# A change to a kernel

A Trainium2 kernel in Tile. Each change is traced through the code before it is run; then its result is given, and at the end why.

## The inputs

From the reference program:

~~~python
D_MODEL = 1024
BATCH = 1
SEQ = 1024
DEPTH = 1
CHUNK = 64
Q_BLOCK = 128
EPS = 1e-6
MLSTM_HEADS = 4
MLSTM_HD = D_MODEL // MLSTM_HEADS
MLSTM_W = MLSTM_HEADS * MLSTM_HD
CONV_K = 4
DIFF_HEADS = 8
DIFF_HD = D_MODEL // (2 * DIFF_HEADS)
DIFF_W = DIFF_HEADS * 2 * DIFF_HD
RET_HEADS = 4
RET_HD = D_MODEL // RET_HEADS
RET_W = RET_HEADS * RET_HD
FFN_HIDDEN = -(-8 * D_MODEL // (3 * 256)) * 256
IN_SIZES = (MLSTM_W, MLSTM_W, MLSTM_W, MLSTM_W, MLSTM_HEADS, MLSTM_HEADS,
            DIFF_W, DIFF_W, DIFF_W,
            RET_W, RET_W, RET_W, RET_W,
            3 * D_MODEL)
N_IN = sum(IN_SIZES)
kernel_name = "hybrid_mlstm_diffattn_retention_block"
_drawn_inputs = setup_inputs
def setup_inputs(seed: int = 0) -> dict:
    key = jax.random.key(seed)
    ks = jax.random.split(key, 16)
    f32 = jnp.float32
    def nrm(kk, shape, scale):
        return jax.random.normal(kk, shape, f32) * scale
    x = nrm(ks[0], (BATCH, SEQ, D_MODEL), 1.0)
    norm_gains = 1.0 + nrm(ks[1], (DEPTH, 4, D_MODEL), 0.05)
    w_in = nrm(ks[2], (DEPTH, D_MODEL, N_IN), D_MODEL ** -0.5)
    mlstm_conv = nrm(ks[3], (DEPTH, CONV_K, 2 * MLSTM_W), CONV_K ** -0.5)
    f_bias = jnp.broadcast_to(jnp.linspace(3.0, 6.0, MLSTM_HEADS, dtype=f32), (DEPTH, MLSTM_HEADS))
    i_bias = jnp.zeros((DEPTH, MLSTM_HEADS), f32)
    mlstm_gate_bias = jnp.stack([i_bias, f_bias], axis=1) + nrm(ks[4], (DEPTH, 2, MLSTM_HEADS), 0.1)
    diff_lambda = nrm(ks[5], (DEPTH, 4, DIFF_HD), 0.1)
    diff_subln = 1.0 + nrm(ks[6], (DEPTH, 2 * DIFF_HD), 0.05)
    w_mlstm_out = nrm(ks[7], (DEPTH, MLSTM_W, D_MODEL), MLSTM_W ** -0.5)
    w_diff_out = nrm(ks[8], (DEPTH, DIFF_W, D_MODEL), DIFF_W ** -0.5)
    w_ret_out = nrm(ks[9], (DEPTH, RET_W, D_MODEL), RET_W ** -0.5)
    w_out = nrm(ks[10], (DEPTH, D_MODEL, D_MODEL), D_MODEL ** -0.5)
    w_ffn_in = nrm(ks[11], (DEPTH, D_MODEL, 2 * FFN_HIDDEN), D_MODEL ** -0.5)
    w_ffn_out = nrm(ks[12], (DEPTH, FFN_HIDDEN, D_MODEL), FFN_HIDDEN ** -0.5)
    return {"x": x, "norm_gains": norm_gains, "w_in": w_in, "mlstm_conv": mlstm_conv,
            "mlstm_gate_bias": mlstm_gate_bias, "diff_lambda": diff_lambda,
            "diff_subln": diff_subln, "w_mlstm_out": w_mlstm_out, "w_diff_out": w_diff_out,
            "w_ret_out": w_ret_out, "w_out": w_out, "w_ffn_in": w_ffn_in,
            "w_ffn_out": w_ffn_out}
def setup_inputs(seed=0):
    import zlib
    import numpy as np
    out = dict(_drawn_inputs(seed))
    spreads = {}
    factors = {}
    for name, (base, spread) in spreads.items():
        noise = np.random.default_rng([zlib.crc32(name.encode()), seed]).standard_normal(out[name].shape)
        drawn = base * np.exp(spread * noise) if base else spread * noise
        out[name] = __import__('jax').numpy.asarray(drawn.astype(out[name].dtype))
    for name, factor in factors.items():
        out[name] = (out[name] * factor).astype(out[name].dtype)
    return out
~~~

## The kernel

This version passes the check below. Parts that the changes do not touch are left out, as marked.

~~~python
import math
from contextlib import ExitStack
import concourse.bass as bass
import concourse.tile as tile
from concourse import mybir
from concourse._compat import with_exitstack
F32 = mybir.dt.float32
F32R = mybir.dt.float32r
BF16 = mybir.dt.bfloat16
AF = mybir.ActivationFunctionType
ALU = mybir.AluOpType
AX = mybir.AxisListType
P = 128
D = 1024
S = 1024
NT = S // P
KT = D // P
HALF = 512
EPS = 1e-6
MH = 4
HD = 256
DH = 8
FF = 2816
FB = FF // P
NEG = -1e30
C_MQ, C_MK, C_MV, C_MO = 0, 1024, 2048, 3072
C_IF = 4096
C_DQ, C_DK, C_DV = 4104, 5128, 6152
C_RQ, C_RK, C_RV, C_RG = 7176, 8200, 9224, 10248
C_G = 11272
N_T, N_WS, N_W, N_D, N_H = 32, 4, 5, 4, 14
@with_exitstack
def trunk(ctx: ExitStack, tc: tile.TileContext, x, norm_gains, w_in, mlstm_conv, mlstm_gate_bias,
# ... lines 34 to 39 left out
    const = ctx.enter_context(tc.tile_pool(name="const", bufs=1))
    pool = ctx.enter_context(tc.tile_pool(name="pool", bufs=2))
    dram = ctx.enter_context(tc.tile_pool(name="dram", bufs=1, space=bass.MemoryType.DRAM))
    psp = ctx.enter_context(tc.tile_pool(name="psp", bufs=8, space=bass.MemoryType.PSUM))
    counter = [0]
    def nm(s):
        counter[0] += 1
        return f"{s}_{counter[0]}"
    def big(shape, dtype=F32, name="t"):
        return pool.tile(shape, dtype, tag="T", bufs=N_T, name=nm(name))
    def small(shape, tag, dtype=F32, bufs=2):
        return pool.tile(shape, dtype, tag=tag, bufs=bufs, name=nm(tag))
    def psum(dense=False):
        return psp.tile([P, HALF], F32, tag="d" if dense else "m", bufs=N_D if dense else 8 - N_D, name=nm("ps"))
    ident = const.tile([P, P], F32, name="ident")
    tri = const.tile([P, P], F32, name="tri")
    retc = const.tile([P, 3 * MH], F32, name="retc")
    gbias = const.tile([P, 2 * MH], F32, name="gbias")
    expo = const.tile([P, 8], F32, name="expo")
    nc.gpsimd.memset(expo, -0.5)
    def gain(i):
        g = big([P, D], name=f"gain{i}")
        nc.scalar.dma_start(g, norm_gains[0, i:i + 1, :].broadcast_to([P, D]))
        return g
    b_dram = [dram.tile([D, S], F32, name=f"branch{i}") for i in range(3)]
    g_dram = [dram.tile([D, S], F32, name=f"gate{i}") for i in range(3)]
    y_dram = dram.tile([D, S], F32, name="y_dram")
    m_dram = dram.tile([MH, P, 8, S], F32, name="m_dram")
    r_dram = dram.tile([MH, P, 8, S], F32, name="r_dram")
    qk_dram = dram.tile([DH, 2, 2, P, S], F32, name="qk_dram")
    dv_dram = dram.tile([S, D], F32, name="dv_dram")
    x2_dram = dram.tile([S, D], F32, name="x2_dram")
    rows_dram = dram.tile([2, MH, S], F32, name="rows_dram")
    def halfs(sh):
        return slice(sh * HALF, (sh + 1) * HALF)
    def half_tile(shape=(P, HALF), dtype=F32):
        return pool.tile(list(shape), dtype, tag="s2k", bufs=N_H, name=nm("s2k"))
    def parts_tile(shape):
        return tuple(pool.tile(list(shape), F32R, tag=t, bufs=N_W, name=nm(t)) for t in ("wh", "wl"))
    def split_sbuf(hi, lo, src):
        nc.scalar.copy(hi, src)
        nc.vector.tensor_sub(lo, src, hi.bitcast(F32))
    def mm3(ps, lhs, rhs, start, stop, more=False):
        (lh, ll), (rh, rl) = lhs, rhs
        nc.tensor.matmul(ps, lh, rh, start=start, stop=False, skip_group_check=more)
        nc.tensor.matmul(ps, lh, rl, start=False, stop=False, skip_group_check=more)
        nc.tensor.matmul(ps, ll, rh, start=False, stop=stop, skip_group_check=more)
    class Act:
        def __init__(self, name):
            self.hi = [[None] * (KT // 2) for _ in range(2)]
            self.lo = [[None] * (KT // 2) for _ in range(2)]
            self.name = name
        def slot(self, sh, kt):
            kp = kt // 2
            if self.hi[sh][kp] is None:
                self.hi[sh][kp] = big([P, 2, HALF], F32R, self.name + "h")
                self.lo[sh][kp] = big([P, 2, HALF], F32R, self.name + "l")
            return self.hi[sh][kp][:, kt % 2, :], self.lo[sh][kp][:, kt % 2, :]
        def tile(self, kt, st):
            h, l = self.slot(st // 4, kt)
            c = slice((st % 4) * P, (st % 4 + 1) * P)
            return h[:, c], l[:, c]
    class Block:
        def __init__(self, specs, run, own=False):
            self.specs, self.run, self.own = specs, run, own
            self.stage = self.w = None
        def load(self):
            if self.stage is None:
                self.stage = []
                for src, shape in self.specs:
                    t = big(shape, F32, "ws") if self.own else pool.tile(shape, F32, tag="ws", bufs=N_WS, name=nm("ws"))
                    nc.sync.dma_start(t, src)
                    self.stage.append(t)
        def split(self):
            self.load()
            if self.w is None:
                self.w = []
                for t, (_, (p, nk, n)) in zip(self.stage, self.specs):
                    if self.own:
                        hi, lo = big([p, nk, n], F32R, "wh"), big([p, nk, n], F32R, "wl")
                        split_sbuf(hi, lo, t)
                        self.w.append([(hi[:, k, :], lo[:, k, :]) for k in range(nk)])
                        continue
                    steps = []
                    for k in range(0, nk, nk // 2):
                        hi, lo = parts_tile([p, nk // 2, n])
                        split_sbuf(hi, lo, t[:, k:k + nk // 2, :])
                        steps += [(hi[:, i, :], lo[:, i, :]) for i in range(nk // 2)]
                    self.w.append(steps)
                self.stage = ()
# ... lines 130 to 149 left out
    def cols_of(w, c, n=P, k0=0, nk=KT):
        return w[k0 * P:(k0 + nk) * P, c:c + n].rearrange("(k p) c -> p k c", p=P), [P, nk, n]
    def proj_half(act, w, sh, evac):
        ps = psum(True)
        for kt in range(KT):
            mm3(ps, w[kt], act.slot(sh, kt), kt == 0, kt == KT - 1)
            if kt == 3:
                yield
        evac(ps, sh)
        yield
    def rsqrt(dst, ss, scale, tag):
        t = small([P, 1], tag + "v", bufs=4)
        nc.vector.tensor_scalar(t, ss, scale, EPS, op0=ALU.mult, op1=ALU.add)
        nc.gpsimd.tensor_tensor(dst, t, expo[:, 0:1], op=ALU.pow)
    def square_sum(src, n, tag):
        junk = small([P, n], "junk", BF16 if n > HALF else F32, bufs=1)
        ss = small([P, 1], tag + "s", bufs=4)
        nc.scalar.activation(junk, src, AF.Square, accum_out=ss)
        return ss
    def norm_factor(src):
        ss = square_sum(src, D, "x")
        rstd = small([P, 1], "xr", bufs=4)
        rsqrt(rstd, ss, 1.0 / D, "x")
        return rstd
    ROLES = ("A11", "A12", "A22", "S1", "S2", "S3", "S4")
    class Seven:
        def __init__(self):
            self.parts = {}
        def slot(self, role, q):
            if (role, q // 2) not in self.parts:
                self.parts[role, q // 2] = big([P, 2, HALF], F32R, role + "h"), big([P, 2, HALF], F32R, role + "l")
            return tuple(t[:, q % 2, :] for t in self.parts[role, q // 2])
        def put(self, role, i, src):
            self.slot(role, 2 * i)
            split_sbuf(*self.parts[role, i], src)
        def drop(self, role):
            for i in range(2):
                self.parts.pop((role, i))
    def turned(src, sh, g, seven, xs):
        for kt in range(KT) if sh == 0 else (4, 5, 0, 1, 6, 7, 2, 3):
            ps = psum()
            for i in range(4):
                nc.tensor.transpose(ps[:, i * P:(i + 1) * P], src[i][:, kt * P:(kt + 1) * P], ident)
            col = pcol[:, g + kt:g + kt + 1]
            role, q = "A" + str(sh + 1) + str(kt // 4 + 1), kt % 4
            if (role, q // 2) not in xs:
                xs[role, q // 2] = big([P, 2, HALF], name="hx")
            x = xs[role, q // 2][:, q % 2, :]
            if role == "A21":
                nc.scalar.activation(x, ps, AF.Copy, scale=col)
            else:
                h, l = seven.slot(role, q)
                nc.scalar.activation(h, ps, AF.Copy, scale=col)
                if kt % 2:
                    nc.vector.scalar_tensor_tensor(l, ps, col, h.bitcast(F32), op0=ALU.mult, op1=ALU.subtract)
                    nc.scalar.activation(x, ps, AF.Copy, scale=col)
                else:
                    nc.vector.tensor_scalar(x, ps, col, None, op0=ALU.mult)
                    nc.vector.tensor_sub(l, x, h.bitcast(F32))
            yield
    def left_sums(seven, xs):
        for role, dst, op, x, y in (("S1", "A22", ALU.add, "A21", "A22"), ("S2", "A22", ALU.subtract, "A22", "A11"),
                                    ("S3", "A21", ALU.subtract, "A11", "A21"), ("S4", "A12", ALU.subtract, "A12", "A22")):
            for i in range(2):
                nc.vector.tensor_tensor(xs[dst, i], xs[x, i], xs[y, i], op=op)
            for i in range(2):
                seven.put(role, i, xs[dst, i])
            yield
        xs.clear()
    LO, HI = slice(0, 4), slice(4, 8)
    class Unit:
        def __init__(self, seven, w, cols, evac, own=False):
            self.seven, self.src, self.cols, self.evac, self.own = seven, w, cols, evac, own
            self.w, self.raw, self.eng = {}, [None, None], nc.vector
        def load(self, u):
            self.raw[u] = big([P, KT, P], name="ws") if self.own else pool.tile([P, KT, P], F32, tag="ws", bufs=N_WS, name=nm("ws"))
            nc.sync.dma_start(self.raw[u], cols_of(self.src, self.cols[u])[0])
        def split(self, *roles):
            (b11, b21), (b12, b22) = ((t[:, LO, :], t[:, HI, :]) for t in self.raw)
            sub = {"T1": (b12, b12, b11), "T2": (b12, b22, b12), "T3": (b11, b12, b11), "T4": (b12, b21, b12)}
            for r in roles:
                if r in sub:
                    src = sub[r][0]
                    self.eng.tensor_tensor(*sub[r], op=ALU.subtract)
                else:
                    src = {"B11": b11, "B21": b21, "B22": b22}[r]
                self.w[r] = parts_tile([P, 4, P])
                split_sbuf(*self.w[r], src)
        def product(self, ps, right, left, more):
            wh, wl = self.w.pop(right)
            for q in range(4):
                mm3(ps, (wh[:, q, :], wl[:, q, :]), self.seven.slot(left, q), q == 0 and not more, q == 3, more)
        def kept(self, ps):
            t = half_tile()
            nc.scalar.copy(t, ps)
            return t
        def p1(self):
            self.x = psum(True)
            self.product(self.x, "B11", "A11", False)
            self.a = self.kept(self.x)
        def p2(self, dense=True):
            z = psum(dense)
            self.product(z, "B21", "A12", False)
            self.evac(0, 0, z, self.a)
        def p6(self):
            self.product(self.x, "T2", "S2", True)
            self.b = self.kept(self.x)
        def p5(self, dense=True):
            self.y = psum(dense)
            self.product(self.y, "T1", "S1", False)
            self.e = self.kept(self.y)
        def p7(self):
            self.product(self.x, "T3", "S3", True)
            self.evac(1, 1, self.x, self.e)
        def p3(self):
            self.product(self.y, "B22", "S4", True)
            self.evac(1, 0, self.y, self.b)
        def p4(self):
            self.product(self.x, "T4", "A22", True)
            self.evac(0, 1, self.x, None)
            self.x = self.y = self.a = self.b = self.e = None
    def steady(units):
        chain = list(units) + [None]
        for i in range(2):
            chain[0].load(i)
        chain[0].split("B11", "B21", "T1", "T2")
        for u, after in zip(chain, chain[1:]):
            yield from follow(u, after)
    def follow(u, after):
# ... lines 279 to 293 left out
        yield
        u.p7()
        if after is not None:
            after.split("B21")
        yield
        u.p3()
        if after is not None:
            after.split("T1")
        yield
        u.p4()
        if after is not None:
            after.split("T2")
        yield
    def begin(units, seven, xs, turns):
        a, b, c = units
        for u in units:
            u.eng = nc.gpsimd
        a.p1()
        a.p2(False)
        b.load(0)
        b.load(1)
        b.split("B11", "B21")
        for _ in range(3):
            next(turns, None)
        b.p1()
        b.p2(False)
        for _ in range(2):
            next(turns, None)
        c.load(0)
        c.load(1)
        c.split("B11", "B21")
        for _ in range(2):
            next(turns, None)
        c.p1()
        c.p2(False)
        for _ in turns:
            pass
        sums = left_sums(seven, xs)
        for u in units:
            u.split("T1")
        next(sums)
        for u in units:
            u.p5(False)
            u.split("T2")
        next(sums)
        for u in units:
            u.p6()
            u.split("T3")
        next(sums)
        for u in units:
            u.p7()
            u.split("B22")
        next(sums)
        for u in units:
            u.p3()
            u.split("T4")
        for u in units:
            u.p4()
    def total(ps, part):
        if part is None:
            part = half_tile()
            nc.scalar.copy(part, ps)
        else:
            nc.vector.tensor_add(part, ps, part)
        return part
    def stored(dst, func=None):
        def evac(j, sh, ps, part):
            if part is None:
                part = half_tile()
                nc.scalar.activation(part, ps, func or AF.Copy)
            else:
                nc.vector.tensor_add(part, ps, part)
                if func is not None:
                    nc.scalar.activation(part, part, func)
            nc.sync.dma_start(dst(j)[:, halfs(sh)], part)
        return evac
    def convolved(dst, blk):
        raw = {}
# ... lines 372 to 384 left out
        def evac(j, sh, ps, part):
            t = raw[j, sh] = half_tile([P, HALF + 3])
            if part is None:
                nc.scalar.copy(t[:, 3:], ps)
            else:
                nc.vector.tensor_add(t[:, 3:], ps, part)
            if sh == 0:
                conv(j, 0)
            if (j, 0) in raw and (j, 1) in raw:
                conv(j, 1)
                del raw[j, 0], raw[j, 1]
        return evac
    def diff_parts(hd):
        up = 0.125 * 2.0 ** (8 * (hd + 1) // DH)
        def evac(j, sh, ps, part):
            src = ps if part is None else total(ps, part)
            scale = up if j == 1 else 1.0
            h, l = half_tile(dtype=F32R), half_tile(dtype=F32R)
            nc.scalar.activation(h, src, AF.Copy, scale=scale)
            nc.vector.scalar_tensor_tensor(l, src, scale, h.bitcast(F32), op0=ALU.mult, op1=ALU.subtract)
            for i, t in enumerate((h, l)):
                nc.sync.dma_start(qk_dram[hd, 1 - j, i][:, halfs(sh)], t.bitcast(F32))
        return evac
    def diff_values(hp):
        def evac(j, sh, ps, part):
            t = total(ps, part)
            tr = psum()
            for i in range(4):
                nc.tensor.transpose(tr[:, i * P:(i + 1) * P], t[:, i * P:(i + 1) * P], ident)
            v = half_tile()
            nc.scalar.copy(v, tr)
            c = (hp * 2 + j) * P
            nc.sync.dma_start(dv_dram[halfs(sh), c:c + P].rearrange("(i p) e -> p i e", p=P), v.rearrange("p (i e) -> p i e", i=4))
        return evac
    u_col = const.tile([P, NT, MH], F32, name="u_col")
    em_col = const.tile([P, NT, MH], F32, name="em_col")
    gc = const.tile([P, NT, 2 * MH], F32, name="gc")
    pcol = const.tile([P, 88], F32, name="pcol")
    sub_col = const.tile([P, 1], F32, name="sub_col")
    neg_lam = const.tile([P, 1], F32, name="neg_lam")
    lam_init = 0.8 - 0.6 * math.exp(0.0)
    def gate_products():
        raw = half_tile([P, 12, 2 * MH])
# ... lines 428 to 433 left out
        for sh, terms in enumerate(((("A11", 0), ("A12", 4)), (("S1", 0), ("A22", 8)))):
# ... lines 435 to 482 left out
        for sh in range(2):
# ... lines 484 to 494 left out
        for sh in range(2):
            nc.vector.tensor_tensor_scan(brow[:, halfs(sh)], reset, lf[:, halfs(sh)], 0.0, op0=ALU.mult, op1=ALU.add)
        def chunks(t):
            return t.rearrange("h (c l) -> h c l", l=P)
# ... lines 499 to 515 left out
        for sh in range(2):
# ... lines 517 to 524 left out
    VA = HD + 2
    def chunk_of(src, u):
        t = u["ch"] = big([P, 8, P], name="ch")
        c = u["c"]
        nc.sync.dma_start(t, src[u["hd"]][:, :, c * P:(c + 1) * P])
    def natural(ch, i):
        ps = psum()
        for j in range(2):
            nc.tensor.transpose(ps[:, j * P:(j + 1) * P], ch[:, i + j, :], ident)
        return ps[:, :HD]
    def natural_k(ch, scale):
        ps = natural(ch, 2)
        kw = half_tile([P, 2, HD], F32R)
        nc.scalar.activation(kw[:, 0, :], ps, AF.Copy, scale=scale)
        nc.vector.scalar_tensor_tensor(kw[:, 1, :], ps, scale, kw[:, 0, :].bitcast(F32), op0=ALU.mult, op1=ALU.subtract)
        return kw
    def natural_v(ch, ones):
        ps = natural(ch, 6)
        t = half_tile([P, 2, VA if ones else HD], F32R)
        if ones:
            nc.gpsimd.memset(t[:, 0, HD:HD + 1].bitcast(F32), 1.0)
            nc.gpsimd.memset(t[:, 0, HD + 1:VA].bitcast(F32), 0.0)
            nc.gpsimd.memset(t[:, 1, HD:VA].bitcast(F32), 0.0)
        split_sbuf(t[:, 0, :HD], t[:, 1, :HD], ps)
        return t
    def both(t):
        return t[:, 0], t[:, 1]
    def cols_at(t, a, b):
        return t[0][:, a:b], t[1][:, a:b]
    def chunk_products(u, d, n):
        num = psum()
        v = both(u["v"])
        mm3(num[:, :n], cols_at(u["w"], 0, P), v, True, u["c"] == 0)
        if u["c"] > 0:
            for j in range(2):
                st = tuple(t[:, j, :] for t in d["parts"])
                mm3(num[:, :n], cols_at(u["w"], P + j * P, 2 * P + j * P), st, False, j == 1)
        return num
    def scores_t(ch):
        ps = psum()
        for j in range(2):
            nc.tensor.matmul(ps[:, :P], ch[:, 2 + j, :], ch[:, j, :], start=j == 0, stop=j == 1)
        return ps[:, :P]
    def finish_chunk(u, spill):
        ps = psum()
        for j in range(2):
            nc.tensor.transpose(ps[:, j * P:(j + 1) * P], u["hn"][:, j * P:(j + 1) * P], ident)
        t = half_tile([P, 2, P])
        nc.vector.tensor_mul(t, ps[:, :HD].rearrange("p (j l) -> p j l", j=2), u["ch"][:, 4:6, :])
        c, hd = u["c"], u["hd"]
        nc.sync.dma_start(spill[hd * HD:(hd + 1) * HD, c * P:(c + 1) * P].rearrange("(j p) s -> p j s", p=P), t)
    def split_state(d):
        d["parts"] = half_tile([P, 2, d["st"].shape[2]], F32R), half_tile([P, 2, d["st"].shape[2]], F32R)
        split_sbuf(*d["parts"], d["st"])
    ml = [{} for _ in range(MH)]
    def mlstm_core():
# ... lines 581 to 637 left out
        def end(u):
            finish_chunk(u, b_dram[0])
            if u["c"] == NT - 1:
                ml[u["hd"]].clear()
        yield from pipelined(m_dram, 0, start, middle, end)
    def pipelined(src, first, start, middle, end):
        units = [dict(hd=hd, c=c) for hd in range(MH) for c in range(NT)]
        before = None
# ... lines 646 to 660 left out
    def diff_load(hd, sh, d):
        d["q", sh] = big([P, 2, HALF], F32R, "dq")
        d["k", sh] = [big([P, 2, HALF], F32R, "dk") for _ in range(2)]
        for i in range(2):
            q, k = (qk_dram[hd, j, i][:, halfs(sh)].rearrange("(c p) s -> p c s", c=2) for j in range(2))
            for a in range(2):
                nc.sync.dma_start(d["k", sh][i][64 * a:64 * a + 64].bitcast(F32), k)
            nc.sync.dma_start(d["q", sh][64 * i:64 * i + 64].bitcast(F32), q)
    def diff_load_v(hd, d):
        d["v"] = big([P, NT, P], name="dv")
        nc.sync.dma_start(d["v"], dv_dram[:, hd * P:(hd + 1) * P].rearrange("(t p) e -> p t e", p=P))
    diff_qk = [{} for _ in range(DH)]
    def half_cols(c):
        return slice((c % 4) * P, (c % 4 + 1) * P)
    def diff_core():
        ndist = dist[0]
        def scores(u):
            hd, qb = u["hd"], u["qb"]
            d = diff_qk[hd]
            slope = 2.0 ** (-8.0 * (hd + 1) / DH)
            kend = (qb + 1) * P
            off = S - kend
            parts = [(0, min(kend, HALF))] + ([(HALF, kend)] if kend > HALF else [])
            last = len(parts) - 1
            sb = u["sb"] = [big([P, kend], name="sb") if kend > HALF else half_tile([P, kend]) for _ in range(2)]
            mx = small([P, 2, 2], "mx", bufs=4)
            sm = u["sm"] = small([P, 2], "sm", bufs=4)
            for c in range(2):
                for n, (a, b) in enumerate(parts):
                    ps = psum()
                    for i in range(2):
                        nc.tensor.matmul(ps[:, :b - a], d["q", qb // 4][:, c, half_cols(qb)], d["k", n][i][:, c, :b - a],
                                         start=i == 0, stop=i == 1)
                    nc.vector.tensor_tensor_reduce(out=sb[c][:, a:b], in0=ps[:, :b - a], in1=ndist[:, off + a:off + b], scale=1.0,
                                                   scalar=-3.0e38 if n == 0 else mx[:, c, 0:1], op0=ALU.add, op1=ALU.max,
                                                   accum_out=mx[:, c, n:n + 1])
                nmx = small([P, 1], "nmx", bufs=4)
                nc.vector.tensor_scalar(nmx, mx[:, c, last:last + 1], -slope, None, op0=ALU.mult)
                nc.scalar.activation(sb[c], sb[c], AF.Exp, bias=nmx, scale=slope, accum_out=sm[:, c:c + 1])
        def weights(u):
            sb, sm = u["sb"], u["sm"]
            u["rec"] = small([P, 2], "rec", bufs=4)
            nc.vector.reciprocal(u["rec"], sm)
            rat = small([P, 1], "rat", bufs=4)
            nc.vector.tensor_scalar(rat, u["rec"][:, 1:2], sm[:, 0:1], neg_lam, op0=ALU.mult, op1=ALU.mult)
            nc.vector.scalar_tensor_tensor(sb[0], sb[1], rat, sb[0], op0=ALU.mult, op1=ALU.add)
        def turn(u):
            qb = u["qb"]
            u["at"] = []
            for g in range((qb + 4) // 4):
                n = min(4, qb + 1 - g * 4)
                ps = psum()
                for i in range(n):
                    kb = g * 4 + i
                    nc.tensor.transpose(ps[:, i * P:(i + 1) * P], u["sb"][0][:, kb * P:(kb + 1) * P], ident)
                at = half_tile()
                (nc.scalar.copy if g == 0 else nc.vector.tensor_copy)(at[:, :n * P], ps[:, :n * P])
                u["at"].append(at)
        def values(u):
            hd, qb = u["hd"], u["qb"]
            v = diff_qk[hd]["v"]
            o_ps = psum()
            for kb in range(qb + 1):
                nc.tensor.matmul(o_ps[:, :P], u["at"][kb // 4][:, half_cols(kb)], v[:, kb, :],
                                 start=kb == 0, stop=kb == qb)
            r1 = u["rec"][:, 0:1]
            ss = square_sum(o_ps[:, :P], P, "d")
            nc.vector.tensor_scalar(ss, ss, r1, r1, op0=ALU.mult, op1=ALU.mult)
            fac = small([P, 1], "dfac", bufs=4)
            rsqrt(fac, ss, 1.0 / P, "d")
            hn = u["hn"] = small([P, HD], "hk", bufs=2)
            nc.vector.tensor_scalar(hn[:, :P], o_ps[:, :P], fac, r1, op0=ALU.mult, op1=ALU.mult)
        out = {}
        def finish(u):
            hd, qb = u["hd"], u["qb"]
            sh = qb // 4
            if qb % 4 == 3:
                out["t"] = half_tile()
            ps = psum()
            nc.tensor.transpose(ps[:, :P], u["hn"][:, :P], ident)
            nc.scalar.activation(out["t"][:, half_cols(qb)], ps[:, :P], AF.Copy, scale=sub_col)
            if qb % 4 == 0:
                nc.sync.dma_start(b_dram[1][hd * P:(hd + 1) * P, halfs(sh)], out["t"])
        units = [dict(hd=hd, qb=qb) for hd in range(DH) for qb in reversed(range(NT))]
# ... lines 745 to 749 left out
        for n, u in enumerate(units):
            hd, qb = u["hd"], u["qb"]
            later = units[n + 2] if n + 2 < len(units) else None
            if hd + 1 < DH:
                if qb == 4:
                    diff_load(hd + 1, 1, diff_qk[hd + 1])
                if qb == 3:
                    diff_load(hd + 1, 0, diff_qk[hd + 1])
                    diff_load_v(hd + 1, diff_qk[hd + 1])
            turn(u)
            if later is not None:
                scores(later)
            if n > 0:
                finish(units[n - 1])
            w = qb + 3
            yield w
            if n + 1 < len(units):
                weights(units[n + 1])
            values(u)
            if qb == 0:
                diff_qk[hd].clear()
            yield w
        finish(units[-1])
    rt = [{} for _ in range(MH)]
    def ret_core():
        retm = half_tile([P, MH, P])
        nc.scalar.dma_start(retm, c_ret)
        def start(u):
            hd, c = u["hd"], u["c"]
            d = rt[hd]
            ch = u["ch"]
            s_ps = scores_t(ch)
            if c < NT - 1:
                u["kw"] = natural_k(ch, retc[:, hd:hd + 1])
            u["v"] = natural_v(ch, False)
            n = 3 * P if c > 0 else P
            w = half_tile([P, n])
            nc.vector.tensor_mul(w[:, :P], s_ps, retm[:, hd, :])
            if c > 0:
                nc.vector.tensor_copy(w[:, P:].rearrange("p (j l) -> p j l", j=2), ch[:, 0:2, :])
            u["w"] = half_tile([P, n], F32R), half_tile([P, n], F32R)
            split_sbuf(*u["w"], w)
        def middle(u):
            hd, c = u["hd"], u["c"]
            d = rt[hd]
            num = chunk_products(u, d, HD)
            ss = square_sum(num[:, :HD], HD, "r")
            t = small([P, 1], "rv1", bufs=4)
            nc.vector.tensor_scalar(t, ss, retc[:, 2 * MH + hd:2 * MH + hd + 1], EPS, op0=ALU.mult, op1=ALU.add)
            fac = small([P, 1], "rfac", bufs=4)
            nc.gpsimd.tensor_tensor(fac, t, expo[:, 0:1], op=ALU.pow)
            if c < NT - 1:
                kv = psum()
                for j in range(2):
                    mm3(kv[:, j * HD:(j + 1) * HD], cols_at(both(u["kw"]), j * P, (j + 1) * P), both(u["v"]), True, True)
                kv = kv.rearrange("p (j e) -> p j e", j=2)
                if c == 0:
                    d["st"] = small([P, 2, HD], "st", bufs=1)
                    nc.vector.tensor_copy(d["st"], kv)
                else:
                    nc.vector.scalar_tensor_tensor(d["st"], d["st"], (1.0 - 2.0 ** (-5.0 - hd)) ** P, kv, op0=ALU.mult, op1=ALU.add)
                split_state(d)
            nc.vector.tensor_mul(fac, fac, retc[:, MH + hd:MH + hd + 1])
            u["hn"] = small([P, HD], "hk", bufs=2)
            nc.scalar.activation(u["hn"], num[:, :HD], AF.Copy, scale=fac)
        def end(u):
            finish_chunk(u, b_dram[2])
            if u["c"] == NT - 1:
                rt[u["hd"]].clear()
        yield from pipelined(r_dram, 4 * MH, start, middle, end)
    bT = [Act("b") for _ in range(3)]
    yT = Act("y")
    BRANCHES = (0, 2, 1)
    def load_branch(b, sh):
        for kt in range(KT):
            t = half_tile()
            nc.sync.dma_start(t, b_dram[b][kt * P:(kt + 1) * P, halfs(sh)])
            h, l = bT[b].slot(sh, kt)
            split_sbuf(h, l, t)
            if kt % 2:
                yield
    def beside(run, side, n):
        for _ in run:
            for _ in range(n):
                next(side, None)
            yield
        for _ in side:
            pass
    def merge_blocks(n):
        b = BRANCHES[n]
        def half(o, sh, w):
            rows = slice(o * P, (o + 1) * P)
            g, y = half_tile(), None
            nc.sync.dma_start(g, g_dram[b][rows, halfs(sh)])
            if n > 0:
                y = half_tile()
                nc.sync.dma_start(y, y_dram[rows, halfs(sh)])
            def evac(ps, sh):
                nc.vector.tensor_mul(g, ps, g)
                if n > 0:
                    nc.gpsimd.tensor_tensor(g, g, y, op=ALU.add)
                if n < 2:
                    nc.sync.dma_start(y_dram[rows, halfs(sh)], g)
                else:
                    h, l = yT.slot(sh, o)
                    split_sbuf(h, l, g)
            return proj_half(bT[b], w, sh, evac)
        def two(w, o, sides):
            for sh in range(2):
                steps = (s for j in range(2) for s in half(o + j, sh, w[j]))
                yield from beside(steps, sides[sh], 1)
        def one(o):
            def run(w):
                for sh in range(2):
                    yield from half(o, sh, w[0])
            return run
        def cols(o):
            return cols_of(w_branch[b], o * P)
        nothing = iter(())
        out = [Block([cols(0), cols(1)], lambda w: two(w, 0, (load_branch(b, 1), nothing)))]
        out += [Block([cols(o)], one(o)) for o in range(2, KT - 2)]
        side = load_branch(BRANCHES[n + 1], 0) if n < 2 else nothing
        out.append(Block([cols(KT - 2), cols(KT - 1)], lambda w: two(w, KT - 2, (nothing, side))))
        return out
    z = [[None] * 4 for _ in range(2)]
    gains = {}
    def norm_steps(sh, i):
        st = sh * 4 + i
        t = z[sh][i]
        xt = big([P, D], name="xr")
        nc.sync.dma_start(xt, x[st * P:(st + 1) * P, :])
        rstd = norm_factor(t)
        yield
        nc.vector.scalar_tensor_tensor(t, t, rstd, gains[1], op0=ALU.mult, op1=ALU.mult)
        nc.vector.tensor_add(xt, xt, t)
        nc.sync.dma_start(x2_dram[st * P:(st + 1) * P, :], xt)
        rstd = norm_factor(xt)
        yield
        nc.scalar.activation(t, xt, AF.Copy, scale=rstd)
    def out_blocks():
        acc = {}
        turns = {sh: turned(z[sh], sh, 80, h2, h2x) for sh in range(2)}
        def run_of(sh, ch, kp):
            def run(w):
                if sh == 0 and ch == 0 and kp == 0:
                    gains[1] = gain(1)
                if kp == 0:
                    acc["ps"] = [psum(ch == 0) for _ in range(4)]
                for i in range(4):
                    for a in range(2):
                        kt = kp * 2 + a
                        mm3(acc["ps"][i], yT.tile(kt, sh * 4 + i), w[0][a], kt == 0, kt == KT - 1)
                    if i % 2:
                        yield
                if sh == 1 and kp == KT // 2 - 1:
                    for _ in range(2):
                        next(turns[0], None)
                if kp == KT // 2 - 1:
                    for i in range(4):
                        if ch == 0:
                            z[sh][i] = big([P, D], name="z")
                        (nc.scalar.copy if i % 2 else nc.vector.tensor_copy)(z[sh][i][:, halfs(ch)], acc["ps"][i])
                    if ch == 1:
                        steps = [norm_steps(sh, i) for i in range(4)]
                        for _ in range(3):
                            for g in steps:
                                next(g, None)
            return run
        def run_last(w):
            before = []
            ups[0].load(0)
            ups[0].load(1)
            for i in range(4):
                ps = psum(True)
                for kt in range(KT):
                    mm3(ps, yT.tile(kt, 4 + i), w[kt // 2][kt % 2], kt == 0, kt == KT - 1)
                    if kt == 3:
                        next(turns[0], None)
                        for g in before:
                            next(g, None)
                        yield
                next(turns[0], None)
                nc.scalar.copy(z[1][i][:, halfs(1)], ps)
                for g in before:
                    next(g, None)
                before = before[-1:] + [norm_steps(1, i)]
                next(before[-1])
                yield
            for _ in turns[0]:
                pass
            z[0][:] = [None] * 4
            ups[0].split("B11", "B21")
            for _ in range(2):
                for g in before:
                    next(g, None)
        out = [Block([cols_of(w_out, ch * HALF, HALF, kp * 2, 2)], run_of(sh, ch, kp))
               for sh, ch in ((0, 0), (0, 1), (1, 0)) for kp in range(KT // 2)]
        out.append(Block([cols_of(w_out, HALF, HALF, kp * 2, 2) for kp in range(KT // 2)], run_last, own=True))
        return out, turns[1]
    NP = FB // 2
    hid = {r: dram.tile([NP, P, HALF], F32, name=f"hid_{r}") for r in ROLES}
    h2 = Seven()
    h2x = {}
    def gated():
# ... lines 954 to 967 left out
        return evac, h
    def up(blk, own=False):
        evac, h = gated()
        u = Unit(h2, w_ffn_in, (blk * P, FF + blk * P), evac, own)
        u.blk, u.h = blk, h
        return u
    def keep(role, p, t):
        nc.sync.dma_start(hid[role][p], t)
    def keep_hidden(first, second):
# ... lines 977 to 991 left out
    def feed_forward(second):
        keep_hidden(*ups[:2])
        last = 7 * (FB - 3)
        for n, _ in enumerate(steady(ups[3:])):
            if n in (last - 8, last - 3):
                next(second)
            if n % 14 == 6:
                keep_hidden(*ups[n // 7 + 2:n // 7 + 4])
        for r in ROLES:
            h2.drop(r)
    def down():
        f = [None] * NT
        w = []
        def load(p):
            w.append([big([P, D], name="wd") for _ in range(2)])
            for i in range(2):
                nc.sync.dma_start(w[p][i], w_ffn_out[(2 * p + i) * P:(2 * p + i + 1) * P, :])
        def right(role, p):
            b11, b12, b21, b22 = (w[p][i][:, halfs(ch)] for i in range(2) for ch in range(2))
            if role == "B11":
# ... lines 1012 to 1030 left out
        def load_left(n):
            while len(left) < min(n, len(order)):
                role_l, role_r, p = order[len(left)]
                if role_r == "B11":
                    load(p)
                t = half_tile()
                nc.sync.dma_start(t, hid[role_l][p])
                left.append(t)
        def make(n):
            while len(ready) < min(n, len(order)):
                k = len(ready)
                _, role_r, p = order[k]
                load_left(k + 1)
                o = [parts_tile([P, HALF]) for _ in range(2)]
                split_sbuf(*o[0], left[k])
                split_sbuf(*o[1], right(role_r, p))
                left[k] = None
                ready.append(o)
        done = [0]
        def operands():
            k = done[0]
            make(k + 1)
            load_left(k + 4)
            done[0] += 1
            o, ready[k] = ready[k], None
            return o
# ... lines 1057 to 1060 left out
        def step(ps, o, j, first, last, more):
            mm3(ps, cols_at(o[0], j * P, (j + 1) * P), o[1], first and not more, last, more)
        def product(ps, more):
            for p in range(NP):
                o = operands()
                for j in range(4):
                    step(ps[j], o, j, p == 0, p == NP - 1, more)
        def finish(st, xt, s2):
            ss = small([P, 1], "xs", bufs=4)
            nc.vector.tensor_add(ss, s2[:, 0:1], s2[:, 1:2])
            rstd = small([P, 1], "xr", bufs=4)
            rsqrt(rstd, ss, 1.0 / D, "x")
            for ch in range(2):
                cs = halfs(ch)
                nc.vector.scalar_tensor_tensor(f[st][:, cs], f[st][:, cs], rstd, gains[3][:, cs], op0=ALU.mult, op1=ALU.mult)
                nc.vector.tensor_add(xt[:, cs], xt[:, cs], f[st][:, cs])
                nc.sync.dma_start(out[st * P:(st + 1) * P, cs], xt[:, cs])
        def squares(st, ch, s2, src=None):
            junk = small([P, HALF], "junk", bufs=1)
            nc.scalar.activation(junk, f[st][:, halfs(ch)] if src is None else src, AF.Square, accum_out=s2[:, ch:ch + 1])
        def x2_of(st):
            xt = big([P, D], name="x2")
            nc.sync.dma_start(xt, x2_dram[st * P:(st + 1) * P, :])
            return xt
# ... lines 1085 to 1090 left out
        py = [psum() for _ in range(4)]
# ... lines 1092 to 1131 left out
    hT, hx = Seven(), {}
    def of(cols, evac, own=False):
        return Unit(hT, w_in, cols, evac, own)
    def head(dst, cols, kinds, hd):
        for i, (c, evac) in enumerate(zip(cols, kinds)):
            c += hd * HD
            yield of((c, c + P), evac(lambda j, i=i: dst[hd][:, 2 * i + j, :], hd))
    units = []
# ... lines 1140 to 1156 left out
    ups = [up(i, own=i == 2) for i in range(FB)]
    units[2].own = True
# ... lines 1159 to 1163 left out
        for i, _ in enumerate(steady(units[3:])):
# ... lines 1165 to 1181 left out
    def need(n):
        while made[0] < n:
            next(dense)
    merges = [b for n in range(3) for b in merge_blocks(n)]
    more, turns = out_blocks()
    def everything():
        yield from projections()
        yield from stream(merges + more)
    dense = everything()
    nc.scalar.dma_start(ident, c_ident)
    hn = []
    def load_x(n):
        for _ in range(n):
            st = len(hn)
            xt = big([P, D], name="x")
            nc.sync.dma_start(xt, x[st * P:(st + 1) * P, :])
            hn.append(xt)
    def normed(st):
        rstd = norm_factor(hn[st])
        nc.vector.tensor_scalar(hn[st], hn[st], rstd, None, op0=ALU.mult)
    load_x(4)
    units[0].load(0)
    units[0].load(1)
    nc.scalar.activation(expo[:, 1:2], expo[:, 0:1], AF.Silu)
    prow = half_tile([P, P])
    nc.vector.memset(prow, 0.0)
    nc.scalar.dma_start(prow[0:64, :], mlstm_conv[0].rearrange("j (b p) -> (j b) p", p=P))
    nc.scalar.dma_start(prow[64:65, :], diff_subln)
    for i in (0, 2):
# ... lines 1211 to 1214 left out
    for st in range(4):
        normed(st)
        load_x(1)
    ps = psum()
    nc.tensor.transpose(ps[:, :P], prow, ident)
    nc.vector.tensor_copy(pcol, ps[:, :88])
    nc.vector.tensor_scalar(sub_col, pcol[:, 64:65], 1.0 - lam_init, None, op0=ALU.mult)
    units[0].split("B11", "B21")
    for _ in turned(hn[:4], 0, 72, hT, hx):
        pass
    for st in range(4, NT):
        normed(st)
    begin(units[:3], hT, hx, turned(hn[4:], 1, 72, hT, hx))
    hn.clear()
    made[0] = 3
    gate_products()
    rows_steps = gate_rows()
    for i in range(14):
        next(dense)
        next(rows_steps, None)
    for _ in rows_steps:
        pass
    def weave(core, rate):
        owed = 0.0
        for w in core:
            owed += rate * w
            while owed >= 1.0:
                next(dense, None)
                owed -= 1.0
    weave(mlstm_core(), 2.6)
    weave(ret_core(), 2.6)
    need(len(units))
    weave(diff_core(), 63 / 892)
    for _ in dense:
        pass
    begin(ups[:3], h2, h2x, turns)
    z[1][:] = [None] * 4
    second = down()
    feed_forward(second)
    for _ in second:
        pass
_INS = ["x", "norm_gains", "w_in", "mlstm_conv", "mlstm_gate_bias", "diff_lambda", "diff_subln",
        "w_mlstm_out", "w_diff_out", "w_ret_out", "w_out", "w_ffn_in", "w_ffn_out"]
_OUTS = [((1, S, D), "float32")]
# ... lines 1259 to 1269 left out
    col = np.concatenate([zeta, gl, gl * gl / HD], axis=1)
# ... lines 1271 to 1274 left out
def kernel(**inputs):
# ... lines 1276 to 1284 left out
    for name, a in given.items():
        a = _np.ascontiguousarray(a)
        arrays[f"in_{name}_dram"] = a
        args.append(nc.dram_tensor(f"in_{name}_dram", a.shape, _mybir.dt.from_np(a.dtype), kind="ExternalInput").ap())
    for i, (shape, dtype) in enumerate(_OUTS):
        dt = _mybir.dt.from_np(_np.dtype(dtype))
        args.append(nc.dram_tensor(f"out_{i}_dram", shape, dt, kind="ExternalOutput").ap())
# ... lines 1292 to 1297 left out
~~~

## The check

Each version is built for the chip and then run in the instruction-level simulator with its race detector on. The run must end, and the outputs must be finite and agree with the reference within bounds. A version can fail by a data race, a semaphore race, a deadlock, NaN or inf, wrong values, a read of memory that it has not written, or a refusal by the build. The simulator fills memory that was never written with NaN and refuses most reads of bytes that still belong to an earlier tile. Tile gives a tile its slot at its first write; tiles of one tag take their slots in the order in which the code first writes them, while other ready work may be reordered; a deadlock over slots is found when the kernel is built.

## Change 1, to the kernel above

~~~diff
--- before.py
+++ after.py
@@ -161,13 +161,14 @@
         t = small([P, 1], tag + "v", bufs=4)
         nc.vector.tensor_scalar(t, ss, scale, EPS, op0=ALU.mult, op1=ALU.add)
         nc.gpsimd.tensor_tensor(dst, t, expo[:, 0:1], op=ALU.pow)
-    def square_sum(src, n, tag):
-        junk = small([P, n], "junk", BF16 if n > HALF else F32, bufs=1)
+    def square_sum(src, n, tag, junk=None):
+        if junk is None:
+            junk = small([P, n], "junk", BF16 if n > HALF else F32, bufs=1)
         ss = small([P, 1], tag + "s", bufs=4)
         nc.scalar.activation(junk, src, AF.Square, accum_out=ss)
         return ss
-    def norm_factor(src):
-        ss = square_sum(src, D, "x")
+    def norm_factor(src, junk=None):
+        ss = square_sum(src, D, "x", junk)
         rstd = small([P, 1], "xr", bufs=4)
         rsqrt(rstd, ss, 1.0 / D, "x")
         return rstd
@@ -185,7 +186,7 @@
         def drop(self, role):
             for i in range(2):
                 self.parts.pop((role, i))
-    def turned(src, sh, g, seven, xs):
+    def turned(src, sh, g, seven, xs, marks=None):
         for kt in range(KT) if sh == 0 else (4, 5, 0, 1, 6, 7, 2, 3):
             ps = psum()
             for i in range(4):
@@ -199,7 +200,9 @@
                 nc.scalar.activation(x, ps, AF.Copy, scale=col)
             else:
                 h, l = seven.slot(role, q)
-                nc.scalar.activation(h, ps, AF.Copy, scale=col)
+                done = nc.scalar.activation(h, ps, AF.Copy, scale=col)
+                if marks is not None:
+                    marks.append(done)
                 if kt % 2:
                     nc.vector.scalar_tensor_tensor(l, ps, col, h.bitcast(F32), op0=ALU.mult, op1=ALU.subtract)
                     nc.scalar.activation(x, ps, AF.Copy, scale=col)
@@ -220,7 +223,7 @@
     class Unit:
         def __init__(self, seven, w, cols, evac, own=False):
             self.seven, self.src, self.cols, self.evac, self.own = seven, w, cols, evac, own
-            self.w, self.raw, self.eng = {}, [None, None], nc.vector
+            self.w, self.raw = {}, [None, None]
         def load(self, u):
             self.raw[u] = big([P, KT, P], name="ws") if self.own else pool.tile([P, KT, P], F32, tag="ws", bufs=N_WS, name=nm("ws"))
             nc.sync.dma_start(self.raw[u], cols_of(self.src, self.cols[u])[0])
@@ -230,7 +233,7 @@
             for r in roles:
                 if r in sub:
                     src = sub[r][0]
-                    self.eng.tensor_tensor(*sub[r], op=ALU.subtract)
+                    nc.vector.tensor_sub(*sub[r])
                 else:
                     src = {"B11": b11, "B21": b21, "B22": b22}[r]
                 self.w[r] = parts_tile([P, 4, P])
@@ -306,21 +309,20 @@
         yield
     def begin(units, seven, xs, turns):
         a, b, c = units
-        for u in units:
-            u.eng = nc.gpsimd
+        for u in (b, c):
+            if u.raw[0] is None:
+                u.load(0)
+                u.load(1)
         a.p1()
         a.p2(False)
-        b.load(0)
-        b.load(1)
         b.split("B11", "B21")
         for _ in range(3):
             next(turns, None)
         b.p1()
         b.p2(False)
+        a.split("T1")
         for _ in range(2):
             next(turns, None)
-        c.load(0)
-        c.load(1)
         c.split("B11", "B21")
         for _ in range(2):
             next(turns, None)
@@ -329,26 +331,13 @@
         for _ in turns:
             pass
         sums = left_sums(seven, xs)
-        for u in units:
-            u.split("T1")
         next(sums)
-        for u in units:
-            u.p5(False)
-            u.split("T2")
-        next(sums)
-        for u in units:
-            u.p6()
-            u.split("T3")
-        next(sums)
-        for u in units:
-            u.p7()
-            u.split("B22")
-        next(sums)
-        for u in units:
-            u.p3()
-            u.split("T4")
-        for u in units:
-            u.p4()
+        for role, p in (("T1", "p5"), ("T2", "p6"), ("T3", "p7"), ("B22", "p3"), ("T4", "p4")):
+            for u in units:
+                if role != "T1" or u is not a:
+                    u.split(role)
+                getattr(u, p)(*([False] if p == "p5" else []))
+            next(sums, None)
     def total(ps, part):
         if part is None:
             part = half_tile()
@@ -719,7 +708,7 @@
         def values(u):
             hd, qb = u["hd"], u["qb"]
             v = diff_qk[hd]["v"]
-            o_ps = psum()
+            o_ps = psum(True)
             for kb in range(qb + 1):
                 nc.tensor.matmul(o_ps[:, :P], u["at"][kb // 4][:, half_cols(kb)], v[:, kb, :],
                                  start=kb == 0, stop=kb == qb)
@@ -759,10 +748,10 @@
             turn(u)
             if later is not None:
                 scores(later)
+            w = qb + 3
+            yield w
             if n > 0:
                 finish(units[n - 1])
-            w = qb + 3
-            yield w
             if n + 1 < len(units):
                 weights(units[n + 1])
             values(u)
@@ -857,7 +846,7 @@
         def two(w, o, sides):
             for sh in range(2):
                 steps = (s for j in range(2) for s in half(o + j, sh, w[j]))
-                yield from beside(steps, sides[sh], 1)
+                yield from beside(steps, sides[sh], 2)
         def one(o):
             def run(w):
                 for sh in range(2):
@@ -883,7 +872,7 @@
         nc.vector.scalar_tensor_tensor(t, t, rstd, gains[1], op0=ALU.mult, op1=ALU.mult)
         nc.vector.tensor_add(xt, xt, t)
         nc.sync.dma_start(x2_dram[st * P:(st + 1) * P, :], xt)
-        rstd = norm_factor(xt)
+        rstd = norm_factor(xt, t)
         yield
         nc.scalar.activation(t, xt, AF.Copy, scale=rstd)
     def out_blocks():
@@ -916,32 +905,25 @@
                                 next(g, None)
             return run
         def run_last(w):
-            before = []
-            ups[0].load(0)
-            ups[0].load(1)
+            for u in ups[:2]:
+                u.load(0)
+                u.load(1)
             for i in range(4):
                 ps = psum(True)
                 for kt in range(KT):
                     mm3(ps, yT.tile(kt, 4 + i), w[kt // 2][kt % 2], kt == 0, kt == KT - 1)
                     if kt == 3:
                         next(turns[0], None)
-                        for g in before:
-                            next(g, None)
                         yield
+                nc.scalar.copy(z[1][i][:, halfs(1)], ps)
+                for _ in norm_steps(1, i):
+                    pass
                 next(turns[0], None)
-                nc.scalar.copy(z[1][i][:, halfs(1)], ps)
-                for g in before:
-                    next(g, None)
-                before = before[-1:] + [norm_steps(1, i)]
-                next(before[-1])
                 yield
             for _ in turns[0]:
                 pass
             z[0][:] = [None] * 4
             ups[0].split("B11", "B21")
-            for _ in range(2):
-                for g in before:
-                    next(g, None)
         out = [Block([cols_of(w_out, ch * HALF, HALF, kp * 2, 2)], run_of(sh, ch, kp))
                for sh, ch in ((0, 0), (0, 1), (1, 0)) for kp in range(KT // 2)]
         out.append(Block([cols_of(w_out, HALF, HALF, kp * 2, 2) for kp in range(KT // 2)], run_last, own=True))
@@ -1200,8 +1182,9 @@
         rstd = norm_factor(hn[st])
         nc.vector.tensor_scalar(hn[st], hn[st], rstd, None, op0=ALU.mult)
     load_x(4)
-    units[0].load(0)
-    units[0].load(1)
+    for u in units[:3]:
+        u.load(0)
+        u.load(1)
     nc.scalar.activation(expo[:, 1:2], expo[:, 0:1], AF.Silu)
     prow = half_tile([P, P])
     nc.vector.memset(prow, 0.0)
@@ -1220,10 +1203,12 @@
     nc.vector.tensor_copy(pcol, ps[:, :88])
     nc.vector.tensor_scalar(sub_col, pcol[:, 64:65], 1.0 - lam_init, None, op0=ALU.mult)
     units[0].split("B11", "B21")
-    for _ in turned(hn[:4], 0, 72, hT, hx):
+    marks = []
+    for _ in turned(hn[:4], 0, 72, hT, hx, marks):
         pass
     for st in range(4, NT):
-        normed(st)
+        with tc.issue_after(marks[st - 2].ins):
+            normed(st)
     begin(units[:3], hT, hx, turned(hn[4:], 1, 72, hT, hx))
     hn.clear()
     made[0] = 3
@@ -1244,7 +1229,7 @@
     weave(mlstm_core(), 2.6)
     weave(ret_core(), 2.6)
     need(len(units))
-    weave(diff_core(), 63 / 892)
+    weave(diff_core(), 60 / 892)
     for _ in dense:
         pass
     begin(ups[:3], h2, h2x, turns)
~~~

### Trace

1. Hunks in order.
 - `square_sum`/`norm_factor` take an optional `junk`, replacing tag "junk".
 - `turned` collects its `h` activations in `marks`.
 - `Unit` drops `eng`; the subtraction becomes `nc.vector.tensor_sub`.
 - `begin` loads b and c first, if not yet loaded, moves `a.split("T1")` up, and becomes a loop over roles with one extra `next(sums, None)`.
 - `values` takes `o_ps` from PSUM tag "d" instead of "m".
 - `finish(units[n - 1])` moves behind the first `yield w`.
 - `beside` in `two` advances its side by 2 instead of 1.
 - `norm_steps` passes `t` as junk.
 - `run_last` loads `ups[0]` and `ups[1]` (tag "ws") and runs each `norm_steps(1, i)` whole.
 - The start loads units 0 to 2, and `normed(4..7)` sits inside `tc.issue_after`.
 - The diff weave rate goes from 63/892 to 60/892.

2. Junk as `t`. `scalar_tensor_tensor` writes t, `tensor_add(xt, xt, t)` reads it, Square of xt writes it, and the last `activation(t, xt, ...)` rewrites it. Is the gained value needed after the add? No: xt holds the sum and goes to `x2_dram`. The shapes are both [P, 1024] F32. The crossings between Vector and Scalar are tile accesses, which get semaphores. The other callers pass None and keep the old tile.

3. `tensor_sub(*sub[r])`. The tuples are (out, in0, in1), the order `split_sbuf` uses for `tensor_sub`. For one unit: T1 is b12-b11, T2 is b22-T1, T3 is T2-b11, B22 is untouched, T4 is b21-T2. T3 writes b11 after B11 was split. The new loop keeps T1, T2, T3, B22, T4 for each unit. The early `a.split("T1")` writes only b12, after a's B11 and B21 were split before `begin`. The guard `u is not a` avoids a second T1.

4. Sums against products. `next(sums)` makes S1, then p5 reads S1; the next makes S2, p6 reads S2; S3, p7; S4, p3. The fifth call runs `xs.clear()` before p4, which reads A22 from `seven.parts`, not from xs. The sixth returns the default. `turned` for this pass has ended, so nothing needs xs.

5. Slots wh/wl, 5 each. When c splits B11 and B21, a's T1 is outstanding: three pairs. In the loop, one extra pair at most stands before its product. Formerly three T1 pairs stood at once. PSUM in `begin`: three x in "d" until p4, three y in "m" until p3, as before; 4 slots each.

6. Tag T (32) in the first `begin`. `units[2]` is own, so two T tiles are now taken at the start. Eight x tiles + 2 + turned pass 0 (8 parts, 4 hx) = 22; pass 1 adds 4 parts and 4 hx, giving 30 even with every x tile counted. At the sums the x tiles have had their last reads. After S2: 12 + 8 hx + 8 + 2 = 30. The S3 subtraction ends A11's hx (28), and its put gives 32. Then A21 ends with S3's put and A22 with S4's subtraction, 28, and S4's put gives 32. Exactly full, but c's two raw tiles already stood there before the change, because `c.load` preceded the sums. No T tile is added in this window.

7. Tag "ws" (4). At the start units 0 and 1 take all four and unit 2 goes to T. In `run_last`, `ups[0]` and `ups[1]` take four. Are earlier block stages still holding slots? The final block is own, so its stages are T; each earlier block's stage ends at its split, which its own run needs. `stream` is left out, but the runs precede `run_last`. `ups[2].raw[0]` is None at the second `begin`, so it loads there into T; `ups[1]` is skipped.

8. T in `run_last`. yT for sh 1: 8; own weights: 8; z: 8; gain: 1; total 25. Turned kt 0..3 brings 6, so 31, and xr of i = 0 gives 32. kt 4 wants three more, over the limit. Does this wait close a cycle? The later mm3 calls for i = 1..3 use existing yT and weights and the four "d" slots; evacuation writes existing z. None needs a new T tile, so they can run while kt 4 waits, then release 16. The old order held the same 31 before kt 4 plus pending xr tiles, so pressure does not grow. The xr of i = 0 ends with its own copy to t.

9. Completeness of z[1]. Every `norm_steps(1, i)` runs after `scalar.copy(z[1][i][:, halfs(1)], ps)`; half 0 was written in `run_of(1, 0, 3)`. `turns[1]` is first advanced in `begin`, later. z[0] is normalised in `run_of(0, 1, 3)`, before `turns[0]` starts.

10. `o_ps` in "d". During diff the dense side is in merges, where `proj_half` holds one "d" tile over a yield. `run_of` with four "d" tiles comes only after 96 merge steps. o_ps is written and read inside one `values` call, so two stand at once. The out-of-view tail of `projections` might add x and y of a last unit; with those the four slots still suffice. Its shape [P, HALF] and its readers (ScalarE, VectorE) are unchanged.

11. Moved `finish`. hn has tag "hk", 2 slots: `values(n-1)` writes, `finish(n-1)` reads before `values(n)` writes the next. `out["t"]` is made at qb 7 and 3 and stored at qb 4 and 0, in unchanged order. The last unit is finished after the loop.

12. The side at rate 2. Branch order is 0, 2, 1. Each merge has 8 + 16 + 8 = 32 yields. The side that loads diff branch 1, sh 0, sits in the last four yields of merge 1, so steps 61 to 64. With two advances per step, step 61 reads heads 0..3 and step 62 heads 4..7. At the old 63 steps, step 62 during diff would read head 7 perhaps before its store is written in program order. How many steps does diff grant now? Printed yields: 2 × (28 + 24) = 104 per head, 832 in all, giving 55. If the hidden part of `diff_core` brings the total to 892, it is 60, one short of step 61. The first read then follows `finish(units[-1])`. Leftover projection steps would only delay it further.

13. Does rate 2 lift T pressure? bT sh 1 takes its 8 slots two steps earlier, beside sh 0's 8: 16, which the middle blocks hold anyway. In the last block's second half sh 0 of that branch is dead. Diff holds about 13 beside this (7 for a head, up to 6 sb), and the distance tile, roughly 30. The side for sh 1 is drained before the second half reads it.

14. `issue_after`. Pass 0 has no A21, so marks holds 8; indices 2..5 exist. The edge holds the Square (the only ScalarE work of `normed`) behind an h activation of kt 2..5. Do those depend on hn[4..7]? No: they read `hn[:4]` and use T slots within the 22 of step 6. No cycle. The vector and gpsimd parts follow the Square by data. The edge carries no synchronisation, and none is relied upon. `.ins` on the returned object is taken as the wrapper's instruction field; the page language names an instruction argument.

15. Weighing. The riskiest new access is the doubled `load_branch` read of `b_dram[1]`; the lowered rate, 60 steps against a first read at step 61, closes it. Next is the T tag, full at 32 in the sums yet not increased, and step 8, where waiting tiles are freed by work needing no T slot. Remaining doubt lies in hidden `stream`, `projections` and the exact yield total. No fault follows from the printed lines; a pass is forecast.

Verdict before the run: it passes the check (chance of passing: 82 in 100).

### Result

The version passed the check. It also gave the right result on a Trainium2 chip.

## Why change 1 passed

A near version produced NaN or inf:

~~~text
NonfiniteError: branch1_73 has 65536 nan elements, 100%
~~~

From that version to this one:

~~~diff
--- before.py
+++ after.py
@@ -1230,5 +1230,5 @@
     weave(ret_core(), 2.6)
     need(len(units))
-    weave(diff_core(), 63 / 892)
+    weave(diff_core(), 60 / 892)
     for _ in dense:
         pass
~~~

The doubled side in `two`, `beside(steps, sides[sh], 2)`, is where this could most easily break. A merge has 8 + 16 + 8 = 32 yields, so `load_branch` for branch 1, half 0, starts at merge step 61. It now reads rows of heads 0 to 3 at step 61 and of heads 4 to 7 at step 62. Before the change, head 7 was read only at step 64.

Head 7's half 0 is stored only by `finish(units[-1])`, after the last yield of `diff_core`. The rule comes from the code: merge steps granted by `weave(diff_core(), ...)` must stay below 62, the step that reads head 7; step 61 reads only heads 0 to 3, whose stores are written long before the end. The printed yields sum to 832. The divisor 892 suggests 60 more in left-out lines, so 60/892 grants at most 60 steps.

At 63/892 up to 63 steps are granted and step 62 falls inside the diff core. The near version's message fits. `branch1` is `b_dram[1]`, and 65536 elements, all NaN, is 128 × 512, one head's rows over one half. Head 7's half 0 is the likely block, since the message names no rows. The load was written before its store, so no dependence on that store could hold it back. The simulator's NaN fill exposed this. The passing kernel at 63/892 was protected by side rate 1.

The trace in hindsight. The forecast was right, and step 12 decided it, by the true cause: "one short of step 61". One count is false: step 1, "one extra `next(sums, None)`". The old `begin` has four `next(sums)`; the new one makes six calls, so two extra. Step 4 already counts six.

Step 12's 60 rested on left-out yields inferred from 892. The near run supports them: the printed 832 alone would grant 58 steps at 63/892 and never reach step 61. Step 13's distance tile and "roughly 30" were guesses, and step 14 guessed at `.ins`. The pass settles that the build accepts `.ins` and finds no slot deadlock, including the full T tag of steps 6 and 8. The right result on the chip is stated for this version; the near version there is not run.

To carry over. When a change speeds up a prefetch interleaved with the producer of its DRAM rows, recount the step at which each row is first read against the steps granted before its last store, and check that the weave rate keeps every read after the store in program order.
